# A change to a kernel

A Trainium2 kernel in raw Bass. Each change is traced through the code before it is run; then its result is given, and at the end why.

## The inputs

From the reference program:

~~~python
D_MODEL = 1024
BATCH = 1
SEQ = 512
DEPTH = 2
CTX_LEN = 256
GRID_W = 64
HEAD_DIM = 64
N_HEADS_A = 8
N_KV_A = 2
N_HEADS_B = 8
N_KV_B = 2
WINDOW = 128
BLOCK = 128
D_FF = -(-8 * D_MODEL // (3 * 256)) * 256
ROPE_THETA = 10000.0
NORM_EPS = 1e-6
NEG_INF = -1e30
Q_A = N_HEADS_A * HEAD_DIM
KV_A = N_KV_A * HEAD_DIM
Q_B = N_HEADS_B * HEAD_DIM
KV_B = N_KV_B * HEAD_DIM
IN_SIZES = (Q_A, KV_A, KV_A, Q_B, KV_B, KV_B, D_MODEL, D_MODEL)
IN_COLS = Q_A + 2 * KV_A + Q_B + 2 * KV_B + 2 * D_MODEL
ROPE_BASE = 10000.0
RW_HEADS = 4
RW_HEAD_DIM = 64
RW_DIM = RW_HEADS * RW_HEAD_DIM
RW_DECAY_RANK = 32
RW_A_RANK = 32
RW_V_RANK = 32
RW_GATE_RANK = 64
RW_GN_EPS = 64e-5
RW_IN = 3 * RW_DIM + RW_DECAY_RANK + RW_A_RANK + RW_GATE_RANK
RET_HEADS = 4
RET_HEAD_DIM = 64
RET_DIM = RET_HEADS * RET_HEAD_DIM
RET_CHUNK = 128
RET_IN = 4 * RET_DIM
MLA_HEADS = 8
MLA_NOPE = 64
MLA_ROPE = 32
MLA_V = 64
MLA_Q_RANK = 384
MLA_KV_RANK = 256
MLA_DIM = MLA_HEADS * MLA_V
ATTN_BLOCK = 128
def setup_inputs(seed=0):
    out = dict(first_inputs(seed))
    for name, value in second_inputs(seed + 1).items():
        if name != "x":
            out[name + "_2"] = value
    return out
def setup_inputs(seed=0):
    import zlib
    import numpy as np
    out = dict(_drawn_inputs(seed))
    spreads = {}
    factors = {'b_ada': 2.802,
     'norm1_g': 8.0,
     'norm2_g': 4.044,
     'q_norm_g': 8.0,
     'k_norm_g': 8.0,
     'sink_a': 8.0,
     'rw_w2_2': 3.706,
     'rw_a0_2': 3.879,
     'rw_k_k_2': 3.875,
     'rw_gn_w_2': 2.873,
     'rw_gn_b_2': 8.0,
     'rw_v0_2': 200.0,
     'mla_q_norm_2': 7.486,
     'mla_kv_norm_2': 4.463,
     'rw_v1_2': 8.0,
     'rw_v2_2': 8.0}
    for name, (base, spread) in spreads.items():
        noise = np.random.default_rng([zlib.crc32(name.encode()), seed]).standard_normal(out[name].shape)
        drawn = base * np.exp(spread * noise) if base else spread * noise
        out[name] = jnp.asarray(drawn.astype(out[name].dtype))
    for name, factor in factors.items():
        out[name] = (out[name] * factor).astype(out[name].dtype)
    return out
~~~

## The kernel

This version passes the check below. Parts that the changes do not touch are left out, as marked.

~~~python
from contextlib import ExitStack
import numpy as np
import concourse.bass as bass
from concourse import mybir
F32 = mybir.dt.float32
F32R = mybir.dt.float32r
I32 = mybir.dt.int32
ALU = mybir.AluOpType
ACT = mybir.ActivationFunctionType
AX_X = mybir.AxisListType.X
P = 128
D = 1024
KD = D // P
S = 512
C = 256
T = S + C
DEPTH = 2
HD = 64
# ... lines 19 to 25 left out
BANK = 512
UNIT = 1024
RING = 4
SPLIT = 2
ADA_COLS = 256
MOD_COLS = 56
Z_KA, Z_VA, Z_KB, Z_VB, Z_QA, Z_QB, Z_GA, Z_GB = 0, 1, 2, 3, 4, 8, 12, 20
# ... lines 33 to 37 left out
CHUNK = 64
# ... lines 39 to 59 left out
    at = 0
# ... lines 61 to 89 left out
        keys, queries = pair_order(2), order[pair_order(8)]
# ... lines 91 to 94 left out
        out.append(np.stack([gate, up], axis=1).reshape(-1, P, UNIT))
# ... lines 96 to 106 left out
        for part in range(2):
# ... lines 108 to 111 left out
        out.append(np.stack([gate, up], axis=1).reshape(-1, P, UNIT))
# ... lines 113 to 119 left out
    parts = {"final1": columns(a["final_norm_g"]), "final2": columns(a["final_norm_2"])}
# ... lines 121 to 146 left out
    before = i[:, None] < i[None, :]
# ... lines 148 to 155 left out
    before, after = np.where(i[None, :] >= i[:, None], 0.0, NEG), np.where(i[None, :] <= i[:, None], 0.0, NEG)
# ... lines 157 to 166 left out
    row, to = (i % CHUNK)[:, None], np.arange(CHUNK)[None, :]
# ... lines 168 to 186 left out
    at, where, rows = 0, {}, []
# ... lines 188 to 191 left out
    return np.ascontiguousarray(np.concatenate(rows, axis=1)), where
class Count:
    def __init__(self, sem):
        self.sem, self.base = sem, 0
    def at(self, n):
        return self.base + n
class Chain:
    def __init__(self, sem):
        self.sem, self.base, self.step, self.loop = sem, 0, 0, None
    def link(self, engine, ins):
        self.step += 1
        ins.then_inc(self.sem, 1)
        value = self.base + self.step
        engine.wait_ge(self.sem, value if self.loop is None else self.loop + value)
    def enter(self, i, per):
        self.base, self.step = self.base + self.step, 0
# ... lines 208 to 210 left out
        self.base, self.step, self.loop = self.base + times * self.per, 0, None
class Gemm:
    def __init__(self, tiles, body, units, parts, segs):
        self.tiles, self.body, self.units, self.parts, self.segs = tiles, body, units, parts, segs
        self.turns = (tiles - 2) // body if (tiles - 2) // body >= 2 else 0
def build(nc, dram, where, where1, where2, where3, n_units):
    with ExitStack() as ctx:
        counts = []
        def count(name):
            counts.append(Count(ctx.enter_context(nc.semaphore(name))))
            return counts[-1]
# ... lines 222 to 224 left out
        def at(name, shape, offset=None, dt=F32):
            if offset is None:
                offset = place["end"]
                place["end"] += -(-4 * int(np.prod(shape[1:])) // 32) * 32
            return nc.alloc_sbuf_tensor_at(name, shape, dt, offset=offset, align_bytes=32), offset
        ring, _ = at("ring", [P, RING, UNIT])
        xL, _ = at("xL", [P, KD, S])
        xC, _ = at("xC", [P, KD, C])
        hL, h_at = at("hL", [P, KD, S])
        hC, _ = at("hC", [P, KD, C])
        low, _ = at("low", [P, KD * T], h_at, F32R)
        high, high_at = at("high", [P, KD * T], None, F32R)
        arena, arena_at = at("arena", [P, Z_TILES * T])
        arena_r, _ = at("arena_r", [P, Z_TILES * T], arena_at, F32R)
        small, _ = at("small", [P, sum(n for _, n in where.values())])
        const, _ = at("const", [P, sum(n for _, n in where1.values())])
        mod, _ = at("mod", [P, MOD_COLS, 2])
        gain, _ = at("gain", [P, 2, KD, 2])
        eps, _ = at("eps", [P, 2])
        stat, _ = at("stat", [P, 32])
        neg_sink, _ = at("neg_sink", [P, 8])
        keep, _ = at("keep", [P, SHIFTED])
        decay_end, _ = at("decay_end", [P, 2, S // CHUNK])
        tmp, _ = at("tmp", [P, 2, T])
        work, work_at = at("work", [P, 2, T])
        rstd, _ = at("rstd", [P, 2, T])
        vtok, _ = at("vtok", [P, T // P, 2 * P])
        w_high, _ = at("w_high", [P, SPLIT, UNIT], work_at, F32R)
# ... lines 253 to 258 left out
        high_f, _ = at("high_f", [P, KD * T], high_at)
        low_f, _ = at("low_f", [P, KD * T], h_at)
        inv_rms, _ = at("inv_rms", [P, S], cond_at)
        const3, _ = at("const3", [P, sum(n for _, n in where3.values())], cond_at + 4 * S)
        inverses, _ = at("inverses", [P, 4, 2, 4, CHUNK], scan_at)
        related, _ = at("related", [P, 4, 4, CHUNK], scan_at + 8192)
        end_mix, _ = at("end_mix", [P, 4, 4, 2, CHUNK], scan_at + 12288)
        states, _ = at("states", [P, S // CHUNK, 2, CHUNK], scan_at + 20480)
        early, _ = at("early", [P, 4, 4, CHUNK], h_at)
        reads, _ = at("reads", [P, 4, 4, CHUNK], h_at + 4096)
        start_mix, _ = at("start_mix", [P, 4, 4, 2, CHUNK], h_at + 8192)
        ps = ctx.enter_context(nc.psum_tensor("ps", [P, 8 * BANK], F32))
# ... lines 271 to 290 left out
        chain_v, chain_s, chain_g = chain("chain_v"), chain("chain_s"), chain("chain_g")
# ... lines 292 to 298 left out
        def con(name):
            at, n = where1[name]
            return const[:, at:at + n]
        def bank(n, w=BANK):
# ... lines 303 to 325 left out
        def split_unit(act, dve, v, c, i, turns, w_high=w_high, w_low=w_low, SPLIT=SPLIT):
            slot, place = (stream["split"] + c) % SPLIT, (stream["used"] + c) % RING
            if act:
                wait_unit(act, stream["used"] + c, turns, i)
                if i is not None or stream["split"] + c >= SPLIT:
                    act.wait_ge(split_used.sem, v + (stream["split"] + 1 - SPLIT))
                act.activation(w_high[:, slot, :], ring[:, place, :], ACT.Copy).then_inc(unit_high.sem, 1)
            if dve:
                dve.wait_ge(unit_high.sem, v + (stream["split"] + 1))
                dve.tensor_tensor(w_low[:, slot, :], ring[:, place, :], w_high[:, slot, :].bitcast(F32),
                                  ALU.subtract).then_inc(unit_free.sem, 1)
# ... lines 337 to 343 left out
        def gemm_tensor(pe, g, inner=(), late=None):
# ... lines 345 to 365 left out
            def beside(t):
# ... lines 367 to 431 left out
        def split_hidden(where_to):
            first = KF * T
            out = []
            if where_to == "both":
                after = 6
                for k in range(KF):
                    if k < after:
                        hi = arena_r[:, first + k * T:first + (k + 1) * T]
                    else:
                        half, n = divmod(k - after, 8)
                        hi = (high, low)[half][:, n * T:(n + 1) * T]
# ... lines 443 to 457 left out
        class Modulation:
# ... lines 459 to 504 left out
            def finish_columns(self, dve, groups, sets):
                c0, n = 2 * self.block0, 2 * self.blocks
                for s in range(2):
                    for h in range(2):
                        got = groups[:, 32 * h:32 * h + n].rearrange("p (b s) -> p b s", s=2)[:, :, s]
                        out = mod[:, c0:c0 + n, s].rearrange("p (b h) -> p b h", h=2)[:, :, h]
                        bias = col(f"b_ada{self.l}", c0, n).rearrange("p (b h) -> p b h", h=2)[:, :, h]
# ... lines 512 to 552 left out
        class Rows:
# ... lines 554 to 582 left out
            def vector_parts(self, dve, t):
                for m in self.by_tile.get(t, ()):
                    n, s = self.steps[m]
                    _, to, both = self.jobs[n]
# ... lines 587 to 622 left out
        with nc.Block() as block:
            @block.sync
            def _(sync):
                sync.dma_start(small[:, :], dram["small"]).then_inc(params_in.sem, 16)
                sync.dma_start(const[:, :], dram["const1"]).then_inc(params_in.sem, 16)
                sync.dma_start(cond[:, :, :], dram["cond"]).then_inc(params_in.sem, 16)
                sync.dma_start(xL[:, :, :], dram["x"]).then_inc(tokens_in.sem, 16)
                sync.dma_start(xC[:, :, :], dram["ctx"]).then_inc(tokens_in.sem, 16)
                first_mod.sync(sync)
                load_units(sync, RING)
                sync.wait_ge(params_in.sem, 48)
            @block.tensor
            def _(pe):
                pe.wait_ge(left_s.sem, 1)
                for t in range(first_mod.hooks):
                    if t == 1:
                        pe.wait_ge(squares_sum.sem, KD - 1)
                        for b, at, w in ((5, 0, S), (6, S, C)):
                            mm = pe.matmul(bank(b, w), con("mean_all"), tmp[:, 1, at:at + w], start=True, stop=True)
                        mm.then_inc(pe_ready.sem, 1)
                    first_mod.tensor_parts(pe, t)
# ... lines 644 to 665 left out
            def _(act):
# ... lines 667 to 674 left out
                act.activation(tmp[:, 0, :], ps[:, 5 * BANK:5 * BANK + T], ACT.Abs_reciprocal_sqrt,
                               bias=eps[:, 0:1]).then_inc(act_ready.sem, 1)
# ... lines 677 to 680 left out
        left_v.base, left_s.base, params_in.base = 2, 1, 48
        squares_in.base, squares_sum.base, pe_ready.base, act_ready.base = KD, KD - 1, 1, 1
        def stream_segs(both):
            return [(0, S, xL)] + ([(S, C, xC)] if both else [])
        def last_norm(gain_of):
            with nc.Block() as block:
                @block.tensor
                def _(pe):
                    mean_of_squares(pe, [(0, 0, S)])
                @block.scalar
                def _(act):
                    act.wait_ge(pe_ready.sem, pe_ready.at(1))
                    act.activation(rstd[:, 0, 0:S], bank(0), ACT.Abs_reciprocal_sqrt, bias=eps[:, 0:1]).then_inc(act_ready.sem, 1)
                @block.vector
                def _(dve):
                    dve.wait_ge(act_ready.sem, act_ready.at(1))
                    inverse_root(dve, rstd[:, 0, 0:S], bank(0), EPS, rstd[:, 1, 0:S])
                    for k in range(KD):
                        dve.scalar_tensor_tensor(xL[:, k, :], xL[:, k, :], gain_of(k), rstd[:, 0, 0:S], ALU.mult,
                                                 ALU.mult).then_inc(vec_ready.sem, 1)
                @block.sync
                def _(sync):
                    for k in range(0, KD, 2):
                        sync.wait_ge(vec_ready.sem, vec_ready.at(k + 2))
                        sync.dma_start(dram["out"][:, k:k + 2, :], xL[:, k:k + 2, :]).then_inc(out_sent.sem, 16)
                    sync.wait_ge(out_sent.sem, 16 * KD // 2)
        class Norm:
# ... lines 708 to 723 left out
            def scalar(self, act, gemms, first):
                act.wait_ge(pe_ready.sem, pe_ready.at(1))
                act.activation(tmp[:, 0, 0:self.total], self.mean, ACT.Abs_reciprocal_sqrt,
                               bias=eps[:, 0:1]).then_inc(act_ready.sem, 1)
# ... lines 728 to 806 left out
        class LateNorm:
# ... lines 808 to 812 left out
            def high(self, act, k, own):
                act.activation(self.halves(k)[0], xL[:, k, :], ACT.Copy, scale=self.gain_of(k)).then_inc(high_ready.sem, 1)
            def low(self, dve, k, own):
                hi, lo = self.halves(k)
                dve.wait_ge(high_ready.sem, high_ready.at(own + k + 1))
                dve.scalar_tensor_tensor(lo, xL[:, k, :], self.gain_of(k), hi.bitcast(F32), ALU.mult,
                                         ALU.subtract).then_inc(low_ready.sem, 1)
            def squares(self, act, t):
# ... lines 821 to 823 left out
                for n, scale in enumerate((1.0, self.twice(t))):
# ... lines 825 to 828 left out
                    act.activation(dst, xL[:, t, :], ACT.Square, scale=scale).then_inc(squares_in.sem, 1)
# ... lines 830 to 839 left out
            def tensor(self, pe):
# ... lines 841 to 845 left out
                pe.matmul(bank(7), con("mean_all"), inv_rms[:, :], start=True, stop=True).then_inc(pe_ready.sem, 1)
            def scalar(self, act):
                if self.twice:
                    act.wait_ge(vec_ready.sem, vec_ready.at(1))
                    act.activation(inv_rms[:, :], bank(7), ACT.Abs_reciprocal_sqrt).then_inc(act_ready.sem, 1)
                    act.activation(first_root[:, :], bank(6), ACT.Abs_reciprocal_sqrt, bias=eps[:, 0:1]).then_inc(act_ready.sem, 1)
                else:
                    act.wait_ge(pe_ready.sem, pe_ready.at(1))
                    act.activation(inv_rms[:, :], bank(7), ACT.Abs_reciprocal_sqrt, bias=eps[:, 0:1]).then_inc(act_ready.sem, 1)
# ... lines 855 to 1005 left out
                def _(sync):
                    run(sync, "sync", stages, saved)
                @block.tensor
                def _(pe):
                    run(pe, "tensor", stages, saved)
                @block.vector
                def _(dve):
                    run(dve, "vector", stages, saved)
                @block.scalar
                def _(act):
                    run(act, "scalar", stages, saved)
                @block.gpsimd
                def _(pool):
                    run(pool, "gpsimd", stages, saved)
# ... lines 1020 to 1031 left out
        class ToZ(Evict):
# ... lines 1033 to 1036 left out
            def scalar(self, act, g, t, c):
                if g.on_scalar:
                    wait_tile(act, g, t)
                    act.activation(z[:, bass.ds(t + g.z0, 1), S:T].rearrange("p a t -> p (a t)"),
                                   bank(4 * (c % 2) + 1, C), ACT.Copy).then_inc(left_s.sem, 1)
# ... lines 1042 to 1052 left out
        class Heads:
# ... lines 1054 to 1057 left out
            values = {3: (Z_VA, 2), 5: (Z_VB, 2)}
# ... lines 1059 to 1076 left out
                        mm = pe.transpose(ps[:, b * BANK + n * P:b * BANK + n * P + P], z[:, tile, n * P:n * P + P], con("ident"))
# ... lines 1078 to 1091 left out
            def scalar_parts(self, act, t):
                if t - 1 in self.values:
                    tile, b = self.values[t - 1]
                    act.wait_ge(values_turned.sem, values_turned.at(1 + (tile == Z_VB)))
                    act.activation(z[:, tile, :], ps[:, b * BANK:b * BANK + T], ACT.Copy).then_inc(values_out.sem, 1)
# ... lines 1097 to 1103 left out
                if t - 2 in self.normed:
# ... lines 1105 to 1109 left out
                    act.activation(self.root[:, 0:w], ps[:, self.SUM * BANK:self.SUM * BANK + w], ACT.Abs_reciprocal_sqrt,
                                   bias=eps[:, 0:1]).then_inc(root_out.sem, 1)
            def vector_parts(self, dve, t):
# ... lines 1113 to 1131 left out
                if t in self.turned:
                    m, tile = self.of_turn.index(t), self.turned[t]
                    if tile in self.normed.values():
                        dve.wait_ge(normed_out.sem, normed_out.at(list(self.normed.values()).index(tile) + 1))
# ... lines 1136 to 1145 left out
            def gpsimd(self, pool):
                for m, tile in enumerate(self.turned.values()):
                    x = z[:, tile, 0:S]
                    pool.wait_ge(turn_sin.sem, turn_sin.at(m + 1))
                    chain_g.link(pool, pool.tensor_tensor(x, x, con("cos1"), ALU.mult))
                    pool.tensor_tensor(x, x, tmp[:, m % 2, 0:S], ALU.add).then_inc(turn_out.sem, 1)
            def finish(self):
                for c, n in ((values_turned, 2), (values_out, 2), (sq_out, 5), (mean_in, 5), (mean_read, 5), (root_out, 5), (normed_out, 5),
                             (turn_sin, 10), (turn_out, 10)):
                    c.base += n
        scores_in, max_out, exp_out, probs_out = (count(n) for n in ("scores_in", "max_out", "exp_out", "probs_out"))
# ... lines 1157 to 1163 stand in the diff
                return e * 1024 + (i % 2 * BANK if pairs[i]["keys"] <= BANK else 0)
            def clear_of(i):
                if i and (pairs[i]["keys"] > BANK or pairs[i - 1]["keys"] > BANK):
                    return i
                return max(0, i - 1)
            def sinks(i):
                return sum(pair["sink"] is not None for pair in pairs[:i])
            def begun(i):
                def count(i):
                    small = [pair["keys"] <= BANK for pair in pairs[i:i + 2]]
                    return min(n, i + 1 + (small == [True, True]))
# ... lines 1175 to 1177 left out
            with nc.Block() as block:
                @block.sync
                def _(sync):
                    for part in beside:
                        part.sync_parts(sync)
                @block.tensor
                def _(pe):
                    def scores(i):
                        pair = pairs[i]
                        for e in range(2):
                            if clear_of(i):
                                pe.wait_ge(exp_out.sem, exp_out.at(2 * (clear_of(i) - 1) + e + 1))
                            if pair["wide"] or e:
                                for c in range(len(pair["scores"][0])):
                                    for f in ((e,) if pair["wide"] else (0, 1)):
                                        q, k, at, w = pair["scores"][f][c]
                                        to = scores_at(i, f) + at
                                        mm = pe.matmul(ps[:, to:to + w], q, k, start=True, stop=True)
                                if pair["wide"]:
                                    mm.then_inc(scores_in.sem, 1)
                        if not pair["wide"]:
                            mm.then_inc(scores_in.sem, 2)
                    def turn(j):
                        pair = pairs[j]
                        tiles = pair["keys"] // P
                        for e in range(2):
                            pe.wait_ge(probs_out.sem, probs_out.at(2 * j + e + 1))
                            if j:
                                pe.wait_ge(turned_out.sem, turned_out.at(2 * j))
                            for m in range(tiles):
                                to = turned_at(j, e) + m * P
                                mm = pe.transpose(ps[:, to:to + P], probs[:, j % 3, e, m * P:m * P + P], con("ident"))
                            mm.then_inc(turned_in.sem, 1)
                    def values(j):
                        pair = pairs[j]
                        pe.wait_ge(turned_out.sem, turned_out.at(2 * j + 2))
                        if beside:
                            pe.wait_ge(heads_out.sem, heads_out.at(j + 1))
                        elif j:
                            pe.wait_ge(heads_copied.sem, heads_copied.at(j))
                        tiles = pair["keys"] // P
# ... lines 1219 to 1223 left out
                        mm.then_inc(heads_in.sem, 1)
# ... lines 1225 to 1236 left out
                def _(dve):
                    def maxima(i):
                        pair = pairs[i]
                        st, keys = stat[:, 8 * (i % 4):8 * (i % 4) + 8], pair["keys"]
                        for e in range(2):
                            dve.wait_ge(scores_in.sem, scores_in.at(2 * i + e + 1))
# ... lines 1243 to 1248 left out
                            if pair["sink"] is not None:
                                dve.tensor_scalar(st[:, 2 + e:3 + e], st[:, e:e + 1], -scale, pair["sink"][e][1],
                                                  ALU.mult, ALU.min).then_inc(max_out.sem, 1)
                            else:
                                dve.tensor_scalar(st[:, 2 + e:3 + e], st[:, e:e + 1], -scale, None,
                                                  ALU.mult).then_inc(max_out.sem, 1)
                    def normalize(j):
                        pair, st = pairs[j], stat[:, 8 * (j % 4):8 * (j % 4) + 8]
                        dve.wait_ge(exp_out.sem, exp_out.at(2 * j + 2))
                        if pair["sink"] is not None:
                            dve.wait_ge(sinks_out.sem, sinks_out.at(sinks(j + 1)))
                            chain_v.link(dve, dve.tensor_tensor(st[:, 4:6], st[:, 4:6], st[:, 6:8], ALU.add))
                        chain_v.link(dve, dve.reciprocal(st[:, 4:6], st[:, 4:6]))
# ... lines 1262 to 1275 stand in the diff
                        for m in begun(i):
                            maxima(m)
                        for part in beside:
                            part.vector_parts(dve, i)
                @block.scalar
                def _(act):
                    def copy(j, e):
                        keys = pairs[j]["keys"]
                        act.wait_ge(turned_in.sem, turned_in.at(2 * j + 2))
                        act.activation(probs[:, j % 3, e, 0:keys], ps[:, turned_at(j, e):turned_at(j, e) + keys],
                                       ACT.Copy).then_inc(turned_out.sem, 1)
                    def exponent(i, e):
                        pair, st = pairs[i], stat[:, 8 * (i % 4):8 * (i % 4) + 8]
                        keys = pair["keys"]
                        act.wait_ge(max_out.sem, max_out.at(2 * i + e + 1))
                        if i >= 3:
                            act.wait_ge(heads_in.sem, heads_in.at(i - 2))
                        act.activation(probs[:, i % 3, e, 0:keys], ps[:, scores_at(i, e):scores_at(i, e) + keys],
                                       ACT.Exp, bias=st[:, 2 + e:3 + e], scale=scale,
                                       accum_out=st[:, 4 + e:5 + e]).then_inc(exp_out.sem, 1)
                    def sink(i):
                        pair, st = pairs[i], stat[:, 8 * (i % 4):8 * (i % 4) + 8]
                        for e in range(2):
                            ins = act.activation(st[:, 6 + e:7 + e], pair["sink"][e][0], ACT.Exp, bias=st[:, 2 + e:3 + e])
                        ins.then_inc(sinks_out.sem, 1)
                    def heads(j):
                        act.wait_ge(heads_in.sem, heads_in.at(j + 1))
                        return act.activation(pairs[j]["y"], ps[:, O_AT:O_AT + P], ACT.Copy)
                    def clear():
                        return act.activation(ps[:, O_AT:O_AT + P], con("ident"), ACT.Copy, scale=0.0)
                    if beside:
                        clear().then_inc(heads_out.sem, 1)
                    for i in range(n + 2):
                        if i < n:
                            exponent(i, 0)
                            exponent(i, 1)
                            if pairs[i]["sink"] is not None:
                                sink(i)
                        if i == n:
                            split_unit(act, None, 0, 0, None, 0)
# ... lines 1316 to 1324 stand in the diff
                                part.scalar_parts(act, i)
                            if beside:
                                act.wait_ge(heads_copied.sem, heads_copied.at(i - 1))
                                clear().then_inc(heads_out.sem, 1)
                            if i == n:
                                split_unit(act, None, 1, 1, None, 0)
                @block.gpsimd
                def _(pool):
                    def split(y, hi, lo):
                        chain_g.link(pool, pool.tensor_copy(hi, y))
                        pool.tensor_tensor(lo, y, hi.bitcast(F32), ALU.subtract)
                    for parts in more:
                        split(*parts)
                    for j, pair in enumerate(pairs):
                        pool.wait_ge(heads_copied.sem, heads_copied.at(j + 1))
                        split(pair["y"], *pair["halves"])
            for part in beside:
                part.finish()
            heads_copied.base += n
            heads_out.base += bool(beside)
            sinks_out.base += sinks(n)
# ... lines 1346 to 1351 stand in the diff
            ctx_tiles = [S // P, S // P + 1]
            def v_of(branch, e, tiles):
                return [z[:, (Z_VA, Z_VB)[branch], m * P + e * HD:m * P + e * HD + HD] for m in tiles]
            for pair in range(4):
                sink = [(col(f"sink{l}", pair + 4 * e), neg_sink[:, pair + 4 * e:pair + 4 * e + 1]) for e in range(2)]
                for n in range(S // P):
# ... lines 1358 to 1360 left out
                    scores = [[(z[r, Z_QA + pair, n * P:n * P + P], z[r, Z_KA, near[0] * P:near[0] * P + w], 0, w),
                               (z[r, Z_QA + pair, n * P:n * P + P], z[r, Z_KA, S:T], w, C)] +
                              [(z[r, Z_QA + pair, n * P:n * P + P], z[r, Z_KA, m * P:m * P + P], w + C, P) for m in after]
                              for r in halves]
                    keys = w + C + len(after) * P
                    first = 0 if n else P
# ... lines 1367 to 1374 stand in the diff
                for n in range(C // P if l == 0 else 0):
                    for branch, (zq, zk) in enumerate(((Z_QA, Z_KA), (Z_QB, Z_KB))):
                        own.append({"scores": [[(z[r, zq + pair, S + n * P:S + n * P + P], z[r, zk, S:T], 0, C)] for r in halves],
                                    "mask": None, "keys": C, "wide": False, "sink": sink if branch == 0 else None,
                                    "y": hC[:, 4 * branch + pair, n * P:n * P + P],
                                    "halves": (z_r[:, zq + pair, S + n * P:S + n * P + P],
                                               loC[:, 4 * branch + pair, n * P:n * P + P]),
                                    "values": [v_of(branch, e, ctx_tiles) for e in range(2)]})
            return pairs + own
# ... lines 1384 to 1524 left out
        def gemm(tiles, body, units, parts, segs, split, on_scalar=False):
# ... lines 1526 to 1528 left out
        def mlp(both, gate, normed, halves, after, beside=None, later=None, also=()):
# ... lines 1530 to 1589 left out
        def place_at(first, n=1):
            return arena[:, first:first + n * UNIT]
        cond0 = place_at(Z_GB * T + 5 * T - 2 * UNIT, 2)
        rows0 = Rows(row_jobs[:3 * KD],
                     {1: 2, 2: 2, 3: 4, 4: 4, 5: 2, 6: 4, 7: 2, 8: 4, 9: 1, 10: 3, 11: 2, 12: 3, 13: 1, 14: 4, 15: 1, 16: 3, 17: 4, 18: 2},
                     cond0, [place_at(Z_GB * T + 5 * T - 4 * UNIT + n * UNIT) for n in range(2)], ps[:, 6 * BANK:8 * BANK], 1,
                     [(19, 0, 2 * KD, 3 * KD, 2 * KD, 2, 1)], True, 18)
# ... lines 1597 to 1603 stand in the diff
                                          ([(None, z_r[:, Z_QA + k, S:T], loC[:, k, :])] if both else []) for k in range(KD)])
            out = gemm(KD, 4, 1, K8, segments(both), [sums.halves(k, both) for k in range(KD)])
            out.z0 = 0
            merge.z0 = 0
            cond1, cond2 = place_at(0, 2), place_at(KF * T - 2 * UNIT, 2)
            rows1 = Rows(row_jobs[3 * KD:] + later[:4], {t: 3 for t in range(KD)}, cond1,
# ... lines 1610 to 1627 left out
        def flat(m):
            return m.rearrange("p a t -> p (a t)")
# ... lines 1630 to 1633 left out
        W_L, W_LW, W_A, W_G, W_KK, W_KP = (pair_array(n) for n in range(6))
# ... lines 1635 to 1639 left out
        class Prepare(Evict):
# ... lines 1641 to 1647 left out
            def scalar(self, act, g, t, c):
                if t < SHIFTED:
# ... lines 1650 to 1652 left out
                    act.activation(tmp[:, t % 2, 1:S + 1], z2[:, t, :], ACT.Copy,
                                   scale=col(f"mu{self.l}", t)).then_inc(mixed.sem, 1)
# ... lines 1655 to 1704 left out
            def scalar_parts(self, act, t):
# ... lines 1706 to 1721 left out
                elif t == 5:
# ... lines 1723 to 1726 left out
                    if l > 0:
                        act.wait_ge(v_rank.sem, v_rank.at(1))
                        act.activation(self.rank_v, ps[0:RW_V, 1 * BANK:2 * BANK], ACT.Copy).then_inc(v_in.sem, 1)
# ... lines 1730 to 1740 left out
                elif t in (14, 15, 17, 18):
                    n = (14, 15, 17, 18).index(t)
                    dst, scale = ((t0, 1.0), (t1, 1.0), (t0, -1.0), (t1, 1.0))[n]
                    act.wait_ge(expo_in.sem, expo_in.at(n + 1))
                    act.activation(dst, dst if n in (0, 3) else W_L, ACT.Exp, scale=scale).then_inc(expo_out.sem, 1)
            def tables(self, tile):
                return (cos_mla, sin_mla) if tile == Z2_KR else (cos_ret, sin_ret)
            def turn(self, dve, t):
                m, tile = list(self.turned).index(t), self.turned[t]
                dve.wait_ge(left_v.sem, left_v.at(tile + 1))
                if m >= 2:
                    dve.wait_ge(turn_out.sem, turn_out.at(m - 1))
                for q in range(4):
                    here, there = slice(32 * q, 32 * q + 32), slice(32 * (q ^ 1), 32 * (q ^ 1) + 32)
                    ins = dve.tensor_tensor(tmp[there, m % 2, 0:S], z2[here, tile, :], self.tables(tile)[1][here, :], ALU.mult)
                ins.then_inc(turn_sin.sem, 1)
# ... lines 1757 to 1762 left out
            def vector_parts(self, dve, t):
# ... lines 1764 to 1810 left out
                elif t == 13:
                    dve.tensor_tensor(t0, W_L, W_LW, ALU.subtract).then_inc(expo_in.sem, 2)
# ... lines 1813 to 1819 left out
                elif t == 16:
# ... lines 1821 to 1824 left out
                    for n in range(2):
                        by_chunk = W_L[:, n, :].rearrange("p (c t) -> p c t", t=CHUNK)
                        end = by_chunk[:, :, CHUNK - 1:CHUNK].to_broadcast([P, S // CHUNK, CHUNK])
# ... lines 1828 to 1855 left out
        class Latents:
# ... lines 1857 to 1876 left out
            def root(self, act, m):
# ... lines 1878 to 1880 left out
                act.activation(self.places(m)[2], bank(self.BANK_AT), ACT.Abs_reciprocal_sqrt, bias=eps[:, 0:1],
                               scale=D / (P * self.groups[m][1])).then_inc(lat_root.sem, 1)
# ... lines 1883 to 1902 left out
        def rwkv_scan(l):
# ... lines 1904 to 1916 left out
            end = whole(W_KP).rearrange("p (q j t) -> p q j t", j=2, t=CHUNK)
            by_chunk = W_L.rearrange("p j (n c t) -> p c n j t", n=tiles, c=2)
            chunks = 2 * tiles
            PRODUCTS, TOKENS, PARTS, LEVELS, EARLY, READS = (2, 4, 6), 0, 2, 4, 6, 0
            SOLVED, STEPS, CHAIN_AT = (7, 7, 7, 2), (6, 6, 4, 2), 6 * BANK + 384
            def mask(name, times=4):
# ... lines 1923 to 1935 left out
            with nc.Block() as block:
# ... lines 1937 to 2098 left out
                def _(pool):
                    for n in range(tiles):
                        pool.wait_ge(mats_out.sem, mats_out.at(3 * n + 1))
                        every = inverses[:, n].rearrange("p k h t -> p (k h) t")
                        pool.tensor_tensor(every, every, mask("eye", 8), ALU.add).then_inc(eye_out.sem, 1)
# ... lines 2104 to 2234 left out
        def mixers(l):
# ... lines 2236 to 2268 left out
            with nc.Block() as block:
                @block.sync
                def _(sync):
                    load_units(sync, u0 + 5 + RING)
                @block.tensor
                def _(pe):
# ... lines 2275 to 2311 left out
                    def turn(src, b):
                        for n in range(tiles):
                            for j in range(2):
                                at = b * BANK + (2 * n + j) * P
                                mm = pe.transpose(ps[:, at:at + P], src[:, j, n * P:n * P + P], con("ident"))
                        mm.then_inc(ret_tok.sem, 1)
                    def scores(half):
                        for n in (2 * half, 2 * half + 1):
                            for j in range(2):
                                for e in range(2):
                                    at = (SCORES[half] + e) * BANK + (2 * (n % 2) + j) * P
                                    mm = pe.matmul(ps[:, at:at + P], K[halves[e], j, n * P:n * P + P],
                                                   Q[halves[e], j, n * P:n * P + P], start=True, stop=True)
                        mm.then_inc(ret_s.sem, 1)
# ... lines 2326 to 2381 left out
                def _(pool):
                    late = lambda m: m[:, :, P:S].rearrange("p j (n t) -> p j n t", t=P)
                    decay = con2("q_decay").rearrange("p (j t) -> p j t", j=2).unsqueeze(2).to_broadcast([P, 2, tiles - 1, P])
                    def queries_cos(m):
                        wait_up(pool, ROTATE[m])
                        pool.tensor_tensor(rope_x[:, m, :], rope_x[:, m, :], cos_mla, ALU.mult).then_inc(rope_cos.sem, 1)
                    pool.tensor_tensor(late(q_late), late(Q), decay, ALU.mult).then_inc(ret_q.sem, 1)
                    queries_cos(0)
                    queries_cos(1)
                @block.scalar
                def _(act):
# ... lines 2393 to 2395 left out
                    def shared(e):
# ... lines 2397 to 2525 left out
        def second_projection(l, normed, beside=None):
# ... lines 2527 to 2553 left out
    parts = constants2()
# ... lines 2555 to 2580 left out
~~~

## The check

Each version is built for the chip and then run in the instruction-level simulator with its race detector on. The run must end, and the outputs must be finite and agree with the reference within bounds. A version can fail by a data race, a semaphore race, a deadlock, NaN or inf, wrong values, a read of memory that it has not written, or a refusal by the build. The simulator fills memory that was never written with NaN and refuses most reads of bytes that still belong to an earlier tile. The race detector takes semaphore waits and drains, with what follows from them, as order. Queue order serves between TensorE's matmuls and transposes, except in the row-tile case below; on another engine it does not order a compute instruction's write after an earlier compute instruction's read, whatever the distance. It also counts as data races, when nothing orders them, two engines on one PSUM bank and 32-partition quadrant, reads included; two matmuls from different row tiles of one tiling mode into one bank and quadrant; and two Pool instructions in which different Q7 cores both read or both write the same 16 partitions, the cores being counted from each operand's start partition. A wait on an engine's compute instruction covers its earlier compute instructions. Most reads of SBUF or PSUM bytes last written under another tensor's name are refused, padding included.

## Change 1, to the kernel above

~~~diff
--- before.py
+++ after.py
@@ -1157,7 +1157,7 @@
         sinks_out, heads_copied = count("sinks_out"), count("heads_copied")
         turned_in, turned_out, heads_in, heads_out = (count(n) for n in ("turned_in", "turned_out", "heads_in", "heads_out"))
         probs = at("probs", [P, 3, 2, T], high_at)[0]
-        def attention(pairs, scale, beside=(), more=(), heads_on_vector=False):
+        def attention(pairs, scale, beside=(), more=()):
             n = len(pairs)
             T_AT, O_AT = 2048, 3584 + 384
             def scores_at(i, e):
@@ -1262,14 +1262,9 @@
                         for e in range(2):
                             p = probs[:, j % 3, e, 0:pair["keys"]]
                             dve.tensor_scalar(p, p, st[:, 4 + e:5 + e], None, ALU.mult).then_inc(probs_out.sem, 1)
-                    def heads(j):
-                        dve.wait_ge(heads_in.sem, heads_in.at(j + 1))
-                        dve.tensor_copy(pairs[j]["y"], ps[:, O_AT:O_AT + P]).then_inc(heads_copied.sem, 1)
                     for i in range(n + 3):
                         if 0 <= i - 1 < n:
                             normalize(i - 1)
-                        if heads_on_vector and i >= 3:
-                            heads(i - 3)
                         if i == n:
                             split_unit(None, dve, 0, 0, None, 0)
                             split_unit(None, dve, 1, 1, None, 0)
@@ -1316,9 +1311,7 @@
                         if 0 <= i - 1 < n:
                             copy(i - 1, 0)
                             copy(i - 1, 1)
-                        if heads_on_vector and i == n + 1:
-                            split_unit(act, None, 1, 1, None, 0)
-                        if i >= 2 and not heads_on_vector:
+                        if i >= 2:
                             ins = heads(i - 2)
                             ins.then_inc(heads_copied.sem, 1)
                             for part in beside:
@@ -1346,6 +1339,175 @@
             for c, m in ((scores_in, 2), (max_out, 2), (exp_out, 2), (probs_out, 2), (turned_in, 2), (turned_out, 2),
                          (heads_in, 1), (heads_out, int(bool(beside)))):
                 c.base += m * n
+        shared_bank = count("shared_bank")
+        def attention_by_bank(pairs, scale, heads_on_vector=False):
+            n = len(pairs)
+            T_AT, O_AT = 6 * BANK, 7 * BANK
+            chunks = [-(-2 * pair["keys"] // BANK) for pair in pairs]
+            chunk0 = [sum(chunks[:i]) for i in range(n + 1)]
+            def scores_at(i, e):
+                return (i % 2) * 3 * BANK + e * (T if pairs[i]["keys"] > BANK else BANK)
+            def sinks(i):
+                return sum(pair["sink"] is not None for pair in pairs[:i])
+            def large(i):
+                return sum(pair["keys"] > BANK for pair in pairs[:i])
+            def flat(i):
+                return probs[:, i % 3].rearrange("p e t -> p (e t)")
+            def of_head(i, e):
+                return flat(i)[:, e * pairs[i]["keys"]:(e + 1) * pairs[i]["keys"]]
+            def chunk(i, c):
+                return c * BANK, min((c + 1) * BANK, 2 * pairs[i]["keys"])
+            with nc.Block() as block:
+                @block.tensor
+                def _(pe):
+                    def scores(i):
+                        pair = pairs[i]
+                        if i >= 2:
+                            pe.wait_ge(exp_out.sem, exp_out.at(2 * (i - 2) + 2))
+                        for c in range(len(pair["scores"][0])):
+                            for f in ((0, 1) if c % 2 == 0 else (1, 0)):
+                                q, k, at, w = pair["scores"][f][c]
+                                to = scores_at(i, f) + at
+                                shared = pair["keys"] > BANK and (f, c) == (0, len(pair["scores"][0]) - 1)
+                                if shared:
+                                    pe.wait_ge(shared_bank.sem, shared_bank.at(large(i + 1)))
+                                mm = pe.matmul(ps[:, to:to + w], q, k, start=True, stop=True)
+                                if pair["keys"] > BANK and (f, c) == (1, 0):
+                                    mm.then_inc(shared_bank.sem, 1)
+                        mm.then_inc(scores_in.sem, 2)
+                    def turn(j, c):
+                        first, end = chunk(j, c)
+                        pe.wait_ge(probs_out.sem, probs_out.at(2 * j + (1 if end <= pairs[j]["keys"] else 2)))
+                        if chunk0[j] + c:
+                            pe.wait_ge(turned_out.sem, turned_out.at(chunk0[j] + c))
+                        for at in range(first, end, P):
+                            to = T_AT + at - first
+                            mm = pe.transpose(ps[:, to:to + P], flat(j)[:, at:at + P], con("ident"))
+                        mm.then_inc(turned_in.sem, 1)
+                    def values(j):
+                        pair = pairs[j]
+                        pe.wait_ge(turned_out.sem, turned_out.at(chunk0[j + 1]))
+                        if j:
+                            pe.wait_ge(heads_copied.sem, heads_copied.at(j))
+                        tiles = pair["keys"] // P
+                        for m in range(tiles):
+                            for e in range(2):
+                                mm = pe.matmul(ps[e * HD:e * HD + HD, O_AT:O_AT + P], pair["values"][e][m],
+                                               of_head(j, e)[:, m * P:m * P + P], start=(m == 0), stop=(m == tiles - 1))
+                        mm.then_inc(heads_in.sem, 1)
+                    scores(0)
+                    scores(1)
+                    for i in range(1, n + 2):
+                        j = i - 1
+                        if j < n:
+                            turn(j, 0)
+                        if i + 1 < n:
+                            scores(i + 1)
+                        if j < n and chunks[j] > 1:
+                            turn(j, 1)
+                        if j >= 1:
+                            values(j - 1)
+                        if j < n and chunks[j] > 2:
+                            turn(j, 2)
+                @block.vector
+                def _(dve):
+                    def maxima(i):
+                        pair = pairs[i]
+                        st, keys = stat[:, 8 * (i % 4):8 * (i % 4) + 8], pair["keys"]
+                        dve.wait_ge(scores_in.sem, scores_in.at(2 * i + 2))
+                        for e in range(2):
+                            part = ps[:, scores_at(i, e):scores_at(i, e) + keys]
+                            if pair["mask"] is not None:
+                                chain_v.link(dve, dve.tensor_tensor_reduce(
+                                    part, part, pair["mask"], 1.0, -3e38, ALU.add, ALU.max, st[:, e:e + 1]))
+                            else:
+                                chain_v.link(dve, dve.tensor_reduce(st[:, e:e + 1], part, AX_X, ALU.max))
+                            if pair["sink"] is not None:
+                                dve.tensor_scalar(st[:, 2 + e:3 + e], st[:, e:e + 1], -scale, pair["sink"][e][1],
+                                                  ALU.mult, ALU.min).then_inc(max_out.sem, 1)
+                            else:
+                                dve.tensor_scalar(st[:, 2 + e:3 + e], st[:, e:e + 1], -scale, None,
+                                                  ALU.mult).then_inc(max_out.sem, 1)
+                    def normalize(j):
+                        pair, st = pairs[j], stat[:, 8 * (j % 4):8 * (j % 4) + 8]
+                        dve.wait_ge(exp_out.sem, exp_out.at(2 * j + 2))
+                        if pair["sink"] is not None:
+                            dve.wait_ge(sinks_out.sem, sinks_out.at(sinks(j + 1)))
+                            chain_v.link(dve, dve.tensor_tensor(st[:, 4:6], st[:, 4:6], st[:, 6:8], ALU.add))
+                        chain_v.link(dve, dve.reciprocal(st[:, 4:6], st[:, 4:6]))
+                        for e in range(2):
+                            p = of_head(j, e)
+                            dve.tensor_scalar(p, p, st[:, 4 + e:5 + e], None, ALU.mult).then_inc(probs_out.sem, 1)
+                    def heads(j):
+                        dve.wait_ge(heads_in.sem, heads_in.at(j + 1))
+                        dve.tensor_copy(pairs[j]["y"], ps[:, O_AT:O_AT + P]).then_inc(heads_copied.sem, 1)
+                    maxima(0)
+                    for i in range(n + 3):
+                        if 0 <= i - 1 < n:
+                            normalize(i - 1)
+                        if i == n:
+                            split_unit(None, dve, 0, 0, None, 0)
+                            split_unit(None, dve, 1, 1, None, 0)
+                        if heads_on_vector and i >= 3:
+                            heads(i - 3)
+                        if i + 1 < n:
+                            maxima(i + 1)
+                @block.scalar
+                def _(act):
+                    def copy(j, c):
+                        first, end = chunk(j, c)
+                        act.wait_ge(turned_in.sem, turned_in.at(chunk0[j] + c + 1))
+                        act.activation(flat(j)[:, first:end], ps[:, T_AT:T_AT + end - first], ACT.Copy).then_inc(turned_out.sem, 1)
+                    def exponent(i, e):
+                        pair, st = pairs[i], stat[:, 8 * (i % 4):8 * (i % 4) + 8]
+                        act.wait_ge(max_out.sem, max_out.at(2 * i + (2 if pair["keys"] > BANK else e + 1)))
+                        if i >= 3:
+                            act.wait_ge(heads_in.sem, heads_in.at(i - 2))
+                        act.activation(of_head(i, e), ps[:, scores_at(i, e):scores_at(i, e) + pair["keys"]],
+                                       ACT.Exp, bias=st[:, 2 + e:3 + e], scale=scale,
+                                       accum_out=st[:, 4 + e:5 + e]).then_inc(exp_out.sem, 1)
+                    def sink(i):
+                        pair, st = pairs[i], stat[:, 8 * (i % 4):8 * (i % 4) + 8]
+                        for e in range(2):
+                            ins = act.activation(st[:, 6 + e:7 + e], pair["sink"][e][0], ACT.Exp, bias=st[:, 2 + e:3 + e])
+                        ins.then_inc(sinks_out.sem, 1)
+                    def heads(j):
+                        act.wait_ge(heads_in.sem, heads_in.at(j + 1))
+                        act.activation(pairs[j]["y"], ps[:, O_AT:O_AT + P], ACT.Copy).then_inc(heads_copied.sem, 1)
+                    for i in range(n + 2):
+                        j = i - 1
+                        if i < n:
+                            exponent(i, 0)
+                        if 0 <= j < n:
+                            copy(j, 0)
+                        if i < n:
+                            exponent(i, 1)
+                        if i == n:
+                            split_unit(act, None, 0, 0, None, 0)
+                        if 0 <= j < n and chunks[j] > 1:
+                            copy(j, 1)
+                        if i < n and pairs[i]["sink"] is not None:
+                            sink(i)
+                        if i >= 2 and not heads_on_vector:
+                            heads(i - 2)
+                        if 0 <= j < n and chunks[j] > 2:
+                            copy(j, 2)
+                        if i == n:
+                            split_unit(act, None, 1, 1, None, 0)
+                @block.gpsimd
+                def _(pool):
+                    for j, pair in enumerate(pairs):
+                        y, (hi, lo) = pair["y"], pair["halves"]
+                        pool.wait_ge(heads_copied.sem, heads_copied.at(j + 1))
+                        chain_g.link(pool, pool.tensor_copy(hi, y))
+                        pool.tensor_tensor(lo, y, hi.bitcast(F32), ALU.subtract)
+            heads_copied.base += n
+            sinks_out.base += sinks(n)
+            shared_bank.base += large(n)
+            turned_in.base += chunk0[n]
+            turned_out.base += chunk0[n]
+            for c, m in ((scores_in, 2), (max_out, 2), (exp_out, 2), (probs_out, 2), (heads_in, 1)):
+                c.base += m * n
         def pairs1(l):
             pairs, own = [], []
             halves = (slice(0, HD), slice(HD, 2 * HD))
@@ -1367,8 +1529,8 @@
                     pairs.append({"scores": scores, "mask": con("mask_band")[:, first:first + keys], "keys": keys,
                                   "wide": False, "sink": sink, "y": hL[:, pair, n * P:n * P + P], "halves": (z_r[:, Z_QA + pair, n * P:n * P + P], loL[:, pair, n * P:n * P + P]),
                                   "values": [v_of(0, e, near + ctx_tiles + after) for e in range(2)]})
-                    pairs.append({"scores": [[(z[r, Z_QB + pair, n * P:n * P + P], z[r, Z_KB, 0:S], 0, S),
-                                              (z[r, Z_QB + pair, n * P:n * P + P], z[r, Z_KB, S:T], S, C)] for r in halves],
+                    pairs.append({"scores": [[(z[r, Z_QB + pair, n * P:n * P + P], z[r, Z_KB, a:b], a, b - a) for a, b in parts]
+                                             for r, parts in zip(halves, (((0, S), (S, T)), ((0, C), (C, T))))],
                                   "mask": None, "keys": T, "wide": False, "sink": None, "y": hL[:, 4 + pair, n * P:n * P + P],
                                   "halves": (z_r[:, Z_QB + pair, n * P:n * P + P], loL[:, 4 + pair, n * P:n * P + P]),
                                   "values": [v_of(1, e, range(T // P)) for e in range(2)]})
@@ -1597,7 +1759,7 @@
         project([input_projection(0, Shifted(lambda k, s: gain[:, 0, k, s:s + 1], lambda k, s: mod[:, k, s:s + 1]), [CondRows(cond0, 0), rows0])])
         for l in range(DEPTH):
             both = l == 0
-            attention(pairs1(l), HD ** -0.5, heads_on_vector=True)
+            attention_by_bank(pairs1(l), HD ** -0.5)
             sums = Merge()
             merge = gemm(KD, 4, 1, [[(0, k, k) for k in range(4)], [(0, 4 + k, 4 + k) for k in range(4)]],
                          segments(both), [[(None, z_r[:, Z_QA + k, 0:S], loL[:, k, :])] +
~~~

### Trace

1. Hunks.
- `attention` loses `heads_on_vector`, the VectorE `heads` and its `heads_copied` increment; ScalarE now always runs `heads`.
- New `shared_bank` and `attention_by_bank`: scores in two 3-bank halves, `T_AT` bank 6, `O_AT` bank 7, `probs` flattened per slot, new counts for `turned_in`/`turned_out`.
- `pairs1`: head 1 of the 768-key pair is cut at `(0, C), (C, T)`.
- The layer loop calls `attention_by_bank` with `heads_on_vector` False.

2. `attention`. With the flag False the remaining lines are those that ran before; the removed `heads_in` wait belonged to the removed VectorE branch. Other callers are left out.

3. Pair shapes. The list alternates band pair (even i) and B pair (odd i, keys 768). Band keys are `w + C + len(after) * P`; `near` and `after` are left out. With `WINDOW = 128` the inner query tiles see three key tiles, giving 640 keys, and the edge tiles 512. Own pairs have 256. Layer 0 has n = 32 + 16 = 48. `chunks`: 512 gives 2, 640 and 768 give 3, 256 gives 1.

4. Bank crossing. B pair at base 1536: head 0 writes 1536..2048 (bank 3) and 2048..2304 (bank 4); head 1 starts at 2304, writes 2304..2560 (bank 4) and 2560..3072 (bank 5). Each matmul stays in one bank. A 640-key band pair at base 0: head 1 starts at 768. The old layout at 0 and 1024 passed and `after` exists as a third piece, which fits w = 256: pieces 768..1024, 1024..1280, 1280..1408, and for head 0 0..256, 256..512, 512..640. None crosses. Were w 384, head 0's second piece would already have crossed 512 in the passing code, so w ≤ 256 holds. Keys 512: heads at 0 and 512, pieces within banks 0 and 1.

5. Two row tiles in the shared bank? Heads use partitions 0..63 and 64..127, so they are different row tiles; the Trainium skill, "PSUM — Partial Sum Buffer", states that these need synchronising on one bank. B pair order: (f0,c0) bank 3, (f1,c0) bank 4 increments `shared_bank`, (f1,c1) bank 5, then (f0,c1) bank 4 waits `large(i + 1)`. Band 640: (f1,c0) into bank 1 increments; c1 writes banks 2 and 0; (f0,c2) into bank 1 waits; (f1,c2) goes to bank 2. `large(i + 1)` counts pair i itself: pair 1 waits 1, pair 2 waits 2, pair 3 waits 3. Each increment follows a wait on the previous value on the same engine, so one increment meets each wait. The incrementing matmul is never the last one, which carries `scores_in`. Closed. All these have `start=True, stop=True`, so cleared written-bits harm no sum.

6. Half reuse. `scores(i)` waits `exp_out` 2(i-2)+2, both exponents of pair i-2, which come after that pair's matmuls through `scores_in` and `max_out`. This orders a bank's change of row tile between pairs and the ScalarE and VectorE reads before the overwrite. `scores(0)` and `scores(1)` rely on the previous block's end.

7. ScalarE against VectorE on scores. `maxima(i)` waits `scores_in` 2i+2. For large pairs `exponent` waits `max_out` 2i+2, after both heads' reductions, so the shared bank is not read by both at once. For small pairs head 0 in bank base and head 1 in base+1 are disjoint. `maxima(i+1)` works in the other half.

8. Bank 6. `turn(j, c)` waits `turned_out` `chunk0[j] + c`, the copy of the preceding chunk; `copy(j, c)` waits `turned_in` one higher. With chunks 2,3,3: `chunk0` = 0,2,5,8; turn(1,0) waits 2, copy(1,2) waits 5. Both engines visit chunks in the same order. Only one engine is on the bank at a time.

9. Bank 7. `values(j)` waits `heads_copied` j; `heads(j)` waits `heads_in` j+1. Heads e write quadrants 0-1 and 2-3, so the two `start` flags clear separate regions. Both use K = 128, the same row tile. With `O_AT` alone in bank 7 nothing else touches it.

10. In-place transposition of `probs`. For keys 768, chunks are 0..512, 512..1024, 1024..1536; head 1 starts at 768, a multiple of P, and 640 likewise. Chunk 0 ends within head 0 and waits `probs_out` 2j+1; others wait 2j+2. For keys 256 the single chunk ends at 512 > 256 and waits 2j+2. `copy` writes only the range its `turn` read, after `turned_in`. Does copy(j,0) meet the normalisation of head 1? For keys 512, 640 and 768 the ranges are disjoint; for keys 256 they overlap, and the 2j+2 wait of `turn`, which `copy` follows through `turned_in`, orders them. `values` reads blocks m of `of_head`, which hold the transposed blocks, after `turned_out` `chunk0[j+1]`. Slot reuse: `exponent(i)` waits `heads_in` i-2, that is `values(i-3)`. `flat` spans 1536 elements, all read bytes written by the exponents under `probs`.

11. `stat` slots of four. `maxima(i+1)` overwrites the slot of pair i-3. ScalarE readers: `sink(i-3)` and exponents precede `exponent(i-1, 1)`, which `scores(i+1)` waited on. Same-engine: the `tensor_scalar` reads of pair i-3 are covered by `max_out` and `probs_out` waits: `exponent(i)` writes `st[4+e]` after `heads_in` i-2, which follows `turn` of pair i-3 and so `normalize(i-4)`. `sink(i)` writes `st[6:8]` behind the same wait. `sink` reads `st[2+e]` after `exponent(i,1)`'s wait on `max_out` 2i+2.

12. Deadlock? TensorE trip i: turn(i-1,0) needs normalize(i-1), which needs exponent(i-1,1), done in ScalarE trip i-1. ScalarE trip i starts with exponent(i,0): `maxima(i)` sits in VectorE trip i-1 and needs scores(i), TensorE trip i-1; `heads_in` i-2 comes from values(i-3), also trip i-1. scores(i+1) needs exponents of i-1. turn(i-1,1) needs copy(i-1,0), behind exponent(i,0). values(i-2) needs `heads(i-3)` and the copies of ScalarE trip i-1. copy(i-1,1) follows turn(i-1,1), heads(i-2) follows values(i-2), turn(i-1,2) follows copy(i-1,1). normalize(i-1) needs sink(i-1), after copy(i-2,1) in trip i-1, satisfied earlier. No cycle forms.

13. Tail. TensorE trip n+1 runs values(n-1); ScalarE trip n+1 runs heads(n-1). At i = n ScalarE splits unit 0, later unit 1; VectorE waits on `unit_high` after normalize(n-1), and ScalarE's copy(n-1,0) needs only that normalise. The `split_used` waits refer to the earlier gemm, whose lines are left out. Nothing reads `w_high` inside the block.

14. Pool overwrites the query tile `z_r[:, zq + pair, ...]` after `heads_copied` j+1, which follows scores(j). Bases: `exp_out`, `probs_out`, `scores_in`, `max_out` gain 2n, `heads_in` and `heads_copied` n, `turned_*` `chunk0[n]`, matching the increments; `heads_out` is untouched.

15. Weighing. No fault is shown by the printed lines. The riskiest new access is the pair of row tiles writing bank 1 or bank 4, closed by `pe.wait_ge(shared_bank.sem, shared_bank.at(large(i + 1)))`, with the ScalarE/VectorE sharing closed by the `max_out` 2i+2 wait. A missed race is the residual risk. The version is expected to pass.

Verdict before the run: it passes the check (chance of passing: 80 in 100).

### Result

The version passed the check.

## Why change 1 passed

A near version failed with a data race:

~~~text
PsumBankConflict: PSUM bank conflict (core 0): Activation READ(ps) and the earlier DVE READ(ps) both use PSUM bank 4, partitions 0-31, and nothing orders them: the earlier instruction is DVE instruction #294 and engine Activation is only synchronized with DVE instructions through #293.
Prior Instruction I-3894 : DVE TensorReduce out=[dt.float32@stat_63_set+9:[[32, 128], [1, 1]]] in=[dt.float32@ps_set+2304:[[4096, 128], [1, 768]]] op=AluOpType.max axis=AxisListType.X  update:S[chain_v]++1
[cut]
~~~

From that version to this one:

~~~diff
--- before.py
+++ after.py
@@ -1461,5 +1461,5 @@
                     def exponent(i, e):
                         pair, st = pairs[i], stat[:, 8 * (i % 4):8 * (i % 4) + 8]
-                        act.wait_ge(max_out.sem, max_out.at(2 * i + e + 1))
+                        act.wait_ge(max_out.sem, max_out.at(2 * i + (2 if pair["keys"] > BANK else e + 1)))
                         if i >= 3:
                             act.wait_ge(heads_in.sem, heads_in.at(i - 2))
~~~

The weakest place is the middle bank of each three-bank half. For a pair with more than `BANK` keys, `scores_at` puts head 1 at offset `T` = 768. Pair 1 has base 1536: head 0 covers columns 1536..2304 and head 1 covers 2304..3072, so bank 4 (2048..2560) holds both.

The rule stands in the Trainium skill, "PSUM — Partial Sum Buffer": two engines on one bank and quadrant collide, reads against reads included and at disjoint columns. The message applies the same rule.

The line that holds it is `act.wait_ge(max_out.sem, max_out.at(2 * i + (2 if pair["keys"] > BANK else e + 1)))`. For large pairs `exponent(i, 0)` waits for the second `max_out` increment, which follows both reductions of `maxima(i)`.

The near version waited only for `2 * i + e + 1`. Its message names I-3894, a `TensorReduce` over 768 elements from +2304, which is head 1 of a 768-key pair; ScalarE was synchronized only through #293, not #294. The Activation read is cut from the message; it is likely `exponent(i, 0)`, whose last 256 columns lie in bank 4.

The shorter wait also stands in `attention`. There `scores_at` separates the heads by `e * 1024`, so they share no bank. A chip run of either version: not run.

The trace in hindsight. The forecast was right. Step 7 decided it: the `max_out` wait at 2i+2 keeps ScalarE off the shared bank until both reductions end, as the near version's message confirms.

Step 4 says "Were w 384, head 0's second piece would already have crossed 512 in the passing code": with `near` and `after` together three tiles, w = 384 leaves `after` empty and keys 640 > `BANK`, so head 0's second piece spans 384..640; that holds. Step 13 is false in "Nothing reads `w_high` inside the block": the VectorE half of `split_unit`, called at `i == n`, reads `w_high` in its subtraction, ordered by its `unit_high` wait.

Steps 3 and 4 rested on the left-out `near` and `after`; steps 6 and 13 on left-out block ends and `split_used` increments. The pass settles these doubts, and the missed-race doubt of step 15, for the simulator only.

To carry over. When a change repacks PSUM so that two heads' score ranges share a bank, recheck each wait that was counted per head: the first reader on another engine must wait until the earlier engine has finished with the whole bank, reads included.
